# Three transformer layers mixing gated convolution and windowed attention, with feed-forward parts

A Trainium2 kernel in raw Bass, and a series of changes to it. Each change is traced through the code, then its result is given.

Weights arrive as units of 128 by 2048 values in two alternating buffers; the scalar engine rounds each into w_hi, the vector engine forms the remainder in w_lo, and the tensor engine adds three products per chunk into eight PSUM banks. Each unit raises w_rounded, w_split and unit_done once, and evac says that the vector engine has read the unit's banks. In the second layer's attention, a loop of three turns follows the sequence from interleaved: 32 group steps of attention with the 96 chunks of the next group's six query and key units between them. The third layer works through four query tiles, putting each tile's output in bank[6 + t % 2], from which the scalar engine fills mix_hi and the vector engine mix_lo. Ordering between engines is by explicit semaphores, and so are the vector engine's waits on its own earlier instructions.

## The inputs

The reference program's inputs, by name, type and shape:

~~~text
x: float32 [1, 512, 1024]
positions: int32 [1, 512]
mix_norm_pre: float32 [2, 1024]
mix_norm_post: float32 [2, 1024]
ffn_norm_pre: float32 [2, 1024]
ffn_norm_post: float32 [2, 1024]
ffn_w_gate_up: float32 [2, 1024, 5632]
ffn_w_down: float32 [2, 2816, 1024]
conv_w_in: float32 [1, 1024, 3072]
conv_w: float32 [1, 3, 1024]
conv_w_out: float32 [1, 1024, 1024]
kv_norm: float32 [1024]
w_kv: float32 [1024, 6144]
w_q: float32 [1, 1024, 3072]
w_o: float32 [1, 1024, 1024]
mix_pre_g_2: float32 [1024]
mix_post_g_2: float32 [1024]
ffn_pre_g_2: float32 [1024]
ffn_post_g_2: float32 [1024]
w_in_2: float32 [1024, 1792]
conv_dw_2: float32 [31, 512]
conv_dw_b_2: float32 [512]
conv_ln_g_2: float32 [512]
conv_ln_b_2: float32 [512]
w_conv_pw_2: float32 [512, 512]
attn_sinks_2: float32 [8]
rel_bias_2: float32 [32, 8]
w_out_2: float32 [1024, 1024]
w_gate_2: float32 [1024, 2816]
w_up_2: float32 [1024, 2816]
w_down_2: float32 [2816, 1024]
~~~

## The kernel

This version passes the check below. Parts that the changes do not touch are left out, as marked.

~~~python
import math
from contextlib import ExitStack
import numpy as np
import concourse.bass as bass
from concourse import mybir
F32 = mybir.dt.float32
F32R = mybir.dt.float32r
BF16 = mybir.dt.bfloat16
I32 = mybir.dt.int32
ACT = mybir.ActivationFunctionType
ALU = mybir.AluOpType
AX = mybir.AxisListType
P = 128
S = 512
D = 1024
KC = D // P
D_FF = 2816
FC = D_FF // P
HD = 64
HALF = HD // 2
EPS = 1e-6
NEG = -1e30
# ... lines 23 to 25 left out
CB = C2 // P
UNIT = 2048
GROUP = 10
MOVE = 8 * 16
CONV_IN = 0
CONV_OUT = CONV_IN + 12
FFN_A = CONV_OUT + 4
DOWN_A = FFN_A + FC
QKV = DOWN_A + FC // 2
ATT_OUT = QKV + 4 * GROUP
FFN_B = ATT_OUT + 4
DOWN_B = FFN_B + FC
# ... lines 38 to 40 left out
FFN_C = OUT2 + 4
DOWN_C = FFN_C + FC
UNITS = DOWN_C + FC // 2
EV_CONV, EV_FFN_A = 0, 12
EV_QKV = EV_FFN_A + FC
EV_FFN_B = EV_QKV + 36
EV_IN2 = EV_FFN_B + FC
EV_FFN_C = EV_IN2 + 7
G_MIX_PRE, G_MIX_POST, G_FFN_PRE, G_FFN_POST = 0, 16, 32, 48
G_KV = 64
G2_MIX_PRE, G2_MIX_POST, G2_FFN_PRE, G2_FFN_POST = 72, 80, 88, 96
CONVW = 104
INV_FREQ = CONVW + TAPS1 * KC
PCOLS = INV_FREQ + 1
CDW = 0
CDB = CDW + TAPS2 * CB
LNG = CDB + CB
LNB = LNG + CB
SINK = LNB + CB
P2COLS = SINK + 8
POST_GAIN = [None, G_MIX_POST, G_FFN_POST, G_MIX_POST + KC, G_FFN_POST + KC, G2_MIX_POST, G2_FFN_POST]
LAST_ROWS = [None, FFN_A - 1, QKV - 1, FFN_B - 1, IN2 - 1, FFN_C - 1, UNITS - 1]
PI_CLAMP = 3.1415925
TWO_PI_1, TWO_PI_2, TWO_PI_3 = 6.28125, 1.9350051879882812e-3, 3.0199159819567528e-7
class SelfOrder:
    def __init__(self, eng, sem):
        self.eng, self.sem, self.n, self.i, self.per = eng, sem, 0, None, 0
    def mark(self, ins):
        ins.then_inc(self.sem, 1)
        self.n += 1
    def value(self, back=0):
        v = self.n - back
        return v if self.i is None else self.per * self.i + v
    def wait(self, back=0):
        self.eng.wait_ge(self.sem, self.value(back))
    def link(self, ins):
        self.mark(ins)
        self.wait()
    def enter(self, i, per):
        self.i, self.per, self.start = i, per, self.n
    def leave(self, turns):
        assert self.n - self.start == self.per, (self.n - self.start, self.per)
        self.i = None
        self.n = self.start + self.per * turns
def run(i, per, v):
    return v if i is None else per * i + v
PAIR_STEPS = (["S0"], ["S1"], ["S2"], ["S3"], ["MAXPERM", "S4"], ["T4", "S5"], ["V4", "T5", "S6"],
              ["V5", "T6", "S7"], ["V6", "T7", "FACTOR"], ["V7", "FACTORPERM"], ["T0"], ["V0", "T1"],
              ["V1", "T2"], ["V2", "T3"], ["V3"], ["OUT"])
ITEM_ORDER = {4: 0, 5: 1, 6: 2, 7: 3, 0: 4, 1: 5, 2: 6, 3: 7}
GROUP_STEPS = [(pair, names) for pair in range(2) for names in PAIR_STEPS]
def interleaved(units, chunks):
    done = 0
    for n, (pair, names) in enumerate(GROUP_STEPS):
        for name in names:
            yield "step", pair, name
        upto = units * chunks * (n + 1) // len(GROUP_STEPS)
        while done < upto:
            yield "chunk", done // chunks, done % chunks
            done += 1
            if done % chunks == 0:
                yield "unit_end", done // chunks - 1, None
def program(nc, x_t, pos, w_all, par, par2, masks, ident_c, zr_c, rel, onehot, skew, out_t):
    ctx = ExitStack()
    with ctx:
        cursor = [-(-nc.sbuf_base // 32) * 32]
        def sb(name, shape, dt=F32, at=None):
            size = int(np.prod(shape[1:])) * (2 if dt == BF16 else 4)
            if at is None:
                at = cursor[0]
                cursor[0] += -(-size // 32) * 32
            assert at + size <= nc.sbuf_usable_end, (name, at + size)
            return nc.alloc_sbuf_tensor_at(name, shape, dt, offset=at)
        def sem(name):
            return ctx.enter_context(nc.semaphore(name))
# ... lines 116 to 163 left out
        ACC, TMP, RQ = 0, 3, 5
# ... lines 165 to 181 left out
        bank = [ctx.enter_context(nc.psum_tensor(f"bank{i}", [P, S], F32)) for i in range(8)]
# ... lines 183 to 210 left out
        mix_ready = sem("mix_ready")
        silu_done = sem("silu_done")
        fff_ready = sem("fff_ready")
        ffhi_done = sem("ffhi_done")
        ff_ready = sem("ff_ready")
        angle_ready = sem("angle_ready")
        trig_done = sem("trig_done")
        rcol_ps = sem("rcol_ps")
        rcol_ready = sem("rcol_ready")
        rope_done = sem("rope_done")
        qk_moved = sem("qk_moved")
        at_scores = sem("at_scores")
        at_negmax = sem("at_negmax")
        at_exp = sem("at_exp")
        at_perm = sem("at_perm")
        at_diff = sem("at_diff")
        at_c0 = sem("at_c0")
        at_cm = sem("at_cm")
        at_scaled = sem("at_scaled")
# ... lines 230 to 264 left out
        PRE_GAIN = [G_MIX_PRE, G_FFN_PRE, None, G_FFN_PRE + KC, G2_MIX_PRE, G2_FFN_PRE]
        def parts_of(u):
            if not QKV <= u < ATT_OUT:
                return [(slice(0, UNIT), None)]
            lam = (u - QKV) % GROUP
            col = G_MIX_PRE + KC if lam < 6 and lam % 2 == 0 else G_KV
            first, chunks = {8: (0, KC // 2), 9: (KC // 2, KC // 2)}.get(lam, (0, KC))
            return [(slice(256 * k, 256 * k + 256), gain(col + first + k)) for k in range(chunks)]
        def gain(col):
            return par_s[:, col:col + 1]
        def pair_count(i, pair, per, n):
            return per * (6 + pair) + n if i is None else run(i, 2 * per, per * pair + n)
        def v_banks(lam):
            return [(bank[2], bank[3]), (bank[0], bank[1]), (bank[4], bank[5])][lam - 6]
        def score_bank(i, it, a):
            return bank[a if i is not None else 2 * (it % 2) + a]
# ... lines 281 to 314 left out
        def _(act):
            order = SelfOrder(act, act_order)
            def round_unit(u, i=None, per=0):
                p = u % 2
                act.wait_ge(w_landed[p], run(i, 8 * per, 16 * (u // 2 + 1)))
                if u >= 2:
                    act.wait_ge(unit_done, run(i, per, u - 1))
                for part, g in parts_of(u):
                    ins = nc.scalar.activation(w_hi[p][:, part], w_raw[p][:, part], ACT.Copy,
                                               scale=1.0 if g is None else g)
                ins.then_inc(w_rounded, 1)
            def rstd(stat, out, width, ready):
                order.link(nc.scalar.activation(out, stat, ACT.Ln, bias=eps_t[:], scale=1.0 / width))
                nc.scalar.activation(out, out, ACT.Exp, scale=-0.5).then_inc(ready, 1)
# ... lines 329 to 372 left out
            def down(u0):
                with act.Fori(0, 4) as i:
                    for l in range(2):
                        round_unit(u0 + l + 2, i, 2)
                for l in (8, 9):
                    if u0 + l + 2 < UNITS:
                        round_unit(u0 + l + 2)
# ... lines 380 to 411 left out
            def attend(pair, name, i):
                def cnt(per, n):
                    return pair_count(i, pair, per, n)
                if name[0] == "S":
                    it = int(name[1])
                    if it == 0:
                        act.wait_ge(at_out, cnt(2, 1))
                    for a in range(2):
                        act.wait_ge(at_scores, cnt(16, 2 * it + a + 1))
                        lo = P if it == 0 else 0
                        src = score_bank(i, it, a)[:, lo:256]
                        if it < 4:
                            act.wait_ge(at_negmax, cnt(12, 2 * it + a + 1))
                            nc.scalar.activation(p0[:, a, it, lo:256], src, ACT.Exp,
                                                 bias=nm0[:, 2 * it + a:2 * it + a + 1]).then_inc(at_exp, 1)
                        else:
                            act.wait_ge(at_negmax, cnt(12, 8 + it - 3))
                            if it > 4:
                                act.wait_ge(at_trans, cnt(16, 2 * (it - 5) + a + 1))
                            n = 2 * (it - 4) + a
                            nc.scalar.activation(pq[:, a, :], src, ACT.Exp, bias=nm[:, n:n + 1]).then_inc(at_exp, 1)
                elif name == "FACTOR":
                    act.wait_ge(at_diff, cnt(1, 1))
                    nc.scalar.activation(c0, cdiff, ACT.Exp).then_inc(at_c0, 1)
                elif name == "V3":
                    for a in range(2):
                        act.wait_ge(at_av, cnt(16, 15 + a))
                        l_rows = slice(HD, P) if a == 0 else slice(0, HD)
                        o_rows = slice(0, HD) if a == 0 else slice(HD, P)
                        nc.scalar.activation(ln_l[o_rows, a, :], bank[6 + a][l_rows, :], ACT.Ln).then_inc(at_rl, 1)
                        act.wait_ge(at_rl, cnt(4, 2 * a + 1))
                        nc.scalar.activation(ln_l[o_rows, a, :], ln_l[o_rows, a, :], ACT.Exp,
                                             scale=-1.0).then_inc(at_rl, 1)
            def move_qk(i, group):
                act.wait_ge(rope_done, run(i, 6, 6 * group + 6))
                for half in range(2):
                    for j in range(4):
                        at = 64 * (j % 2) + 32 * half
                        act.dma_start(qk[at:at + 32, j // 2::2, :],
                                      qk_next[32 * j:32 * j + 32, half::2, :]).then_inc(qk_moved, 16)
# ... lines 452 to 469 left out
            def mix_hi_block(b):
                act.wait_ge(at_out, 2 * b + 3)
                nc.scalar.activation(mix_hi[:, b, :], o_t[:, b, :], ACT.Copy).then_inc(mixhi_done, 1)
            act.wait_ge(qk_moved, MOVE * 4)
            for b in range(6):
                mix_hi_block(b)
# ... lines 476 to 489 left out
            def make_taps(n):
                for b, tap in [shared_taps.pop(0) for _ in range(min(n, len(shared_taps)))]:
                    act.wait_ge(gated, b + 1)
                    w = par2_s[:, CDW + tap * CB + b:CDW + tap * CB + b + 1]
                    src = u2[:, b, tap:tap + S]
                    if tap == 0:
                        nc.scalar.activation(c2[:, b, :], src, ACT.Identity, scale=w,
                                             bias=par2_s[:, CDB + b:CDB + b + 1]).then_inc(tap_made, 1)
                    else:
                        if tap > 2 or b:
                            act.wait_ge(tap_added, (TAPS2 - 1) * b + tap - 2 if tap > 2 else (TAPS2 - 1) * b)
                        nc.scalar.activation(tap_out[tap % 2][:], src, ACT.Copy, scale=w).then_inc(tap_made, 1)
            act.wait_ge(par2_loaded, 16)
            for l in range(7):
# ... lines 504 to 511 left out
            def exponentials(t):
                lo = P if t == 0 else 0
                act.wait_ge(b_negmax, t + 1)
                x = p2s[t % 2]
                for hh in range(8):
                    nc.scalar.activation(x[:, hh, lo:256], x[:, hh, lo:256], ACT.Exp,
                                         bias=nm2s[t % 2][:, hh:hh + 1],
                                         accum_out=l2s[t % 2][:, hh:hh + 1]).then_inc(b_exp, 1)
                nc.scalar.activation(es2s[t % 2], es2s[t % 2], ACT.Exp).then_inc(b_exp, 1)
            exponentials(0)
            for t in range(4):
                lo = P if t == 0 else 0
                if t < 3:
                    exponentials(t + 1)
                act.wait_ge(rl2_ready, t + 1)
                x = p2s[t % 2]
                for hh in range(8):
                    act.wait_ge(b_exp, 9 * t + hh + 1)
                    nc.scalar.activation(x[:, hh, lo:256], x[:, hh, lo:256], ACT.Copy,
                                         scale=rl2[:, hh:hh + 1]).then_inc(b_prob, 1)
                make_taps(4)
                act.wait_ge(b_av, t + 1)
                nc.scalar.activation(mix_hi[:, 0:4, t * P:(t + 1) * P],
                                     bank[6 + t % 2][:].rearrange("p (b c) -> p b c", b=4),
                                     ACT.Copy).then_inc(mixhi_done, 1)
            make_taps(2 * TAPS2)
            act.wait_ge(ln_sum, 1)
            nc.scalar.activation(work[:, 4, :], bank[0][:], ACT.Copy, scale=1.0 / C2).then_inc(ln_mean, 1)
            for b in range(CB):
                act.wait_ge(ln_cent, b + 1)
                nc.scalar.activation(work[:, b, :], c2[:, b, :], ACT.Square).then_inc(ln_sq, 1)
            act.wait_ge(ln_var, 1)
            rstd(bank[1][:], work[:, 5, :], C2, ln_r)
            for b in range(CB):
# ... lines 546 to 548 left out
            for b in range(CB):
                act.wait_ge(z_done, b + 1)
                nc.scalar.activation(x_hi[:, b, :], c2[:, b, :], ACT.Copy).then_inc(zhi_done, 1)
            act.wait_ge(unit_done, PW2 + 1)
            for m in range(4):
                nc.scalar.activation(mix_hi[:, 4 + m, :], bank[m][:], ACT.Copy).then_inc(mixhi_done, 1)
            round_unit(PW2 + 2)
            for l in range(3):
# ... lines 557 to 563 left out
        def _(dve):
            order = SelfOrder(dve, dve_order)
            v = nc.vector
            def rest_unit(u, i=None, per=0):
                p = u % 2
                dve.wait_ge(w_rounded, run(i, per, u + 1))
                for part, g in parts_of(u):
                    hi = w_hi[p][:, part].bitcast(F32)
                    if g is None:
                        ins = v.tensor_tensor(w_lo[p][:, part], w_raw[p][:, part], hi, ALU.subtract)
                    else:
                        ins = v.scalar_tensor_tensor(w_lo[p][:, part], w_raw[p][:, part], g, hi,
                                                     ALU.mult, ALU.subtract)
                ins.then_inc(w_split, 1)
# ... lines 578 to 586 left out
            def xadd(t, m):
                if m < 1:
                    return
                dve.wait_ge(xsq_done, KC * t + m + 1)
                if m > 1:
                    dve.wait_ge(xacc_done, 7 * t + m - 1)
                v.tensor_tensor(work[:, ACC, :], work[:, ACC, :], work[:, 1 + m % 2, :], ALU.add).then_inc(xacc_done, 1)
            def post_norm(t):
                last = LAST_ROWS[t]
                for m in range(KC):
                    if m < KC - 1:
                        dve.wait_ge(y_done, 7 * (t - 1) + m + 1)
                    else:
                        dve.wait_ge(unit_done, last + 1)
                    v.tensor_copy(y[:, m, :], bank[m][:]).then_inc(y_copied, 1)
                    if m >= 2:
# ... lines 603 to 610 left out
            def residual(t, m):
                order.link(v.scalar_tensor_tensor(work[:, TMP + m % 2, :], y[:, m, :], gain(POST_GAIN[t] + m),
                                                  work[:, RQ, :], ALU.mult, ALU.mult))
                v.tensor_tensor(h[:, m, :], h[:, m, :], work[:, TMP + m % 2, :], ALU.add).then_inc(h_ready, 1)
# ... lines 615 to 629 left out
            def scaled(dst, src, r=None):
                return v.tensor_tensor(dst, src, r_pre[:] if r is None else r, ALU.mult)
            def banks_of(l):
                n = 2 * ((l + 2) % 4)
                return bank[n], bank[n + 1]
# ... lines 635 to 664 left out
            def down(u0):
                with dve.Fori(0, 4) as i:
                    for l in range(2):
                        rest_unit(u0 + l + 2, i, 2)
                for l in (8, 9):
                    if u0 + l + 2 < UNITS:
                        rest_unit(u0 + l + 2)
# ... lines 672 to 695 left out
            for l in range(12):
# ... lines 697 to 708 left out
                elif l % 3 == 1:
# ... lines 710 to 716 left out
                    dve.wait_ge(evac, l + 1)
                    order.wait()
                    for tap in range(TAPS1):
                        for m in range(2):
# ... lines 721 to 724 left out
                            else:
                                order.wait(1)
                                ins = v.scalar_tensor_tensor(cv[:, m, :], src, w, cv[:, m, :], ALU.mult, ALU.add)
                            order.mark(ins)
                else:
                    if g3:
                        dve.wait_ge(mixhi_done, 2 * g3)
                    for m in range(2):
                        ins = scaled(cg[:, m, :], b[m][:])
                        if m:
                            ins.then_inc(evac, 1)
                        else:
                            order.mark(ins)
                    order.wait()
                    dve.wait_ge(evac, l + 1)
                    for m in range(2):
                        v.tensor_tensor(cg[:, m, :], cg[:, m, :], cv[:, m, :], ALU.mult).then_inc(mixf_ready, 1)
                    for m in range(2):
                        c = 2 * g3 + m
                        dve.wait_ge(mixhi_done, c + 1)
                        v.tensor_tensor(mix_lo[:, c, :], cg[:, m, :], mix_hi[:, c, :].bitcast(F32),
                                        ALU.subtract).then_inc(mix_ready, 1)
                if l:
                    rest_unit(l + 2)
# ... lines 749 to 755 left out
            v.tensor_tensor(cos_t[:], cos_t[:], r_pre[:], ALU.mult)
            order.mark(v.tensor_tensor(sin_t[:], sin_t[:], r_pre[:], ALU.mult))
            dve.wait_ge(rcol_ps, 1)
            v.tensor_copy(r_col[:], bank[2][:, 0:8]).then_inc(rcol_ready, 1)
            v.memset(cm, 0.0).then_inc(at_out, 1)
            for b in range(3):
                order.mark(v.memset(v1s[b][:, :, :, HD:2 * HD], 1.0))
            order.wait()
            dve.wait_ge(rcol_ready, 1)
            def rotate(lam, b, i, group):
                br, is_k = lam // 2, lam % 2
                f = 1.0 if is_k else HD ** -0.5
                dst = [qk_next[:, 4 * br + 2 * is_k + n, :] for n in range(2)]
                if br:
                    dst = [d.rearrange("p (r n) -> p n r", r=4) for d in dst]
                def part(slot, which, table):
                    return v.scalar_tensor_tensor(turned[:, slot, :], b[which][:], f, table[:], ALU.mult, ALU.mult)
                def seen(slot):
                    t_ = turned[:, slot, :]
                    return t_.rearrange("p (n r) -> p n r", r=4) if br else t_
                if group or lam:
                    dve.wait_ge(rope_done, run(i, 6, 6 * group + lam))
                part(0, 0, cos_t)
                order.mark(part(1, 1, sin_t))
                part(2, 1, cos_t)
                part(3, 0, sin_t).then_inc(evac, 1)
                order.wait()
                order.mark(v.tensor_tensor(dst[0], seen(0), seen(1), ALU.subtract))
                dve.wait_ge(evac, run(i, 9, EV_QKV + 9 * group + lam + 1))
                v.tensor_tensor(dst[1], seen(2), seen(3), ALU.add).then_inc(rope_done, 1)
            def take_v(lam, b):
                br = lam - 6
                for t in range(4):
                    src = b[t // 2][:, (t % 2) * 256:(t % 2) * 256 + 256]
                    src = src.rearrange("p (a c d) -> p a c d", a=2, c=2)
                    col = r_col[:, (4 if br == 0 else 0) + t:(4 if br == 0 else 0) + t + 1]
                    dst = v1s[br][:, t, :, :].rearrange("p a (c d) -> p a c d", c=3)[:, :, 0:3:2, :]
                    ins = v.tensor_scalar(dst, src, col, None, ALU.mult)
                ins.then_inc(evac, 1)
            def attend(pair, name, i):
                def cnt(per, n):
                    return pair_count(i, pair, per, n)
                if name[0] == "S" and int(name[1]) < 4:
                    it = int(name[1])
                    lo = P if it == 0 else 0
                    for a in range(2):
                        dve.wait_ge(at_scores, cnt(16, 2 * it + a + 1))
                        v.tensor_reduce(nm0[:, 2 * it + a:2 * it + a + 1], score_bank(i, it, a)[:, lo:256],
                                        AX.X, ALU.max, negate=True).then_inc(at_negmax, 1)
                elif name[0] == "S":
                    it = int(name[1])
                    n = 2 * (it - 4)
                    for a in range(2):
                        dve.wait_ge(at_scores, cnt(16, 2 * it + a + 1))
                        ins = v.tensor_reduce(nm[:, n + a:n + a + 1], score_bank(i, it, a)[:, 0:256],
                                              AX.X, ALU.max, negate=True)
# ... lines 812 to 814 left out
                    if it == 7:
                        dve.wait_ge(at_negmax, cnt(12, 12))
                        v.tensor_tensor(cdiff, nm, nm0r, ALU.subtract).then_inc(at_diff, 1)
                elif name == "MAXPERM":
                    dve.wait_ge(at_perm, cnt(2, 1))
                    order.link(v.tensor_copy(nm0r, bank[4][:, 0:8]))
                elif name[0] == "T":
# ... lines 822 to 824 left out
                    for a in range(2):
# ... lines 826 to 828 left out
                        if it < 4:
# ... lines 830 to 832 left out
                            if c == 1:
                                v.tensor_copy(dst[:, 0], src[:, 0]).then_inc(at_ptcopy, 1)
                            else:
                                v.tensor_copy(dst, src).then_inc(at_ptcopy, 1)
                        else:
                            v.tensor_copy(pt[:, a, :], bank[4 + a][:, 0:256]).then_inc(at_ptcopy, 1)
# ... lines 839 to 845 left out
                elif name == "FACTORPERM":
                    dve.wait_ge(at_perm, cnt(2, 2))
                    order.link(v.tensor_copy(c0n, bank[5][:, 0:8]))
                    for t in range(4):
                        lo = P if t == 0 else 0
                        for a in range(2):
                            dve.wait_ge(at_exp, cnt(16, 2 * t + a + 1))
                            v.tensor_scalar(p0[:, a, t, lo:256], p0[:, a, t, lo:256],
                                            c0n[:, 2 * t + a:2 * t + a + 1], None, ALU.mult).then_inc(at_scaled, 1)
                elif name == "OUT":
                    for a in range(2):
                        dve.wait_ge(at_rl, cnt(4, 2 * a + 2))
                        rows = slice(0, HD) if a == 0 else slice(HD, P)
                        blk = 6 + pair if i is None else 2 * i + pair
                        dst = o_t[rows, blk, :].rearrange("p (n r) -> p r n", r=4)
                        v.tensor_tensor(dst, bank[6 + a][rows, :].rearrange("p (r n) -> p r n", r=4),
                                        ln_l[rows, a, :].rearrange("p (r n) -> p r n", r=4),
                                        ALU.mult).then_inc(at_out, 1)
            for lam in range(GROUP):
                dve.wait_ge(unit_done, QKV + lam + 1)
                if lam < 6:
                    rotate(lam, banks_of(lam), None, 0)
                elif lam != 8:
                    take_v(min(lam, 8), v_banks(min(lam, 8)))
                if 1 <= lam <= 7:
                    rest_unit(QKV + lam + 2)
            with dve.Fori(0, 3) as i:
                order.enter(i, 2 * 6 + 6 * 2)
                u0 = QKV + GROUP
                for lam in range(2):
                    rest_unit(u0 + lam, i, GROUP)
                for kind, x, y_ in interleaved(6, 16):
                    if kind == "step":
                        attend(x, y_, i)
                    elif kind == "unit_end":
                        dve.wait_ge(unit_done, run(i, GROUP, u0 + x + 1))
                        if x == 0:
                            dve.wait_ge(qk_moved, run(i, MOVE, MOVE))
                        rotate(x, (bank[2], bank[3]), i, 1)
                        rest_unit(u0 + x + 2, i, GROUP)
                for lam in range(6, GROUP):
                    dve.wait_ge(unit_done, run(i, GROUP, u0 + lam + 1))
                    if lam != 8:
                        take_v(min(lam, 8), v_banks(min(lam, 8)))
                    if lam < 8:
                        rest_unit(u0 + lam + 2, i, GROUP)
            order.leave(3)
            rest_unit(ATT_OUT)
            rest_unit(ATT_OUT + 1)
            def mix_lo_block(b):
                dve.wait_ge(mixhi_done, KC + b + 1)
                v.tensor_tensor(mix_lo[:, b, :], o_t[:, b, :], mix_hi[:, b, :].bitcast(F32),
                                ALU.subtract).then_inc(mix_ready, 1)
            for b in range(6):
                mix_lo_block(b)
# ... lines 901 to 914 left out
            order.mark(v.tensor_scalar(nsink, par2_s[:, SINK:SINK + 8], -1.0, None, ALU.mult))
            order.wait()
            dve.wait_ge(xr_ready, 5)
            taps = [(tap, 2 + b) for tap in range(TAPS2) for b in range(2)]
            def conv_taps(n):
                for tap, b in [taps.pop(0) for _ in range(min(n, len(taps)))]:
                    w = par2_s[:, CDW + tap * CB + b:CDW + tap * CB + b + 1]
                    src = u2[:, b, tap:tap + S]
                    if tap == 0:
                        ins = v.tensor_scalar(c2[:, b, :], src, w, par2_s[:, CDB + b:CDB + b + 1], ALU.mult, ALU.add)
                    else:
                        order.wait(1)
                        ins = v.scalar_tensor_tensor(c2[:, b, :], src, w, c2[:, b, :], ALU.mult, ALU.add)
                    order.mark(ins)
            for l in range(7):
                dve.wait_ge(unit_done, IN2 + l + 1)
                b = banks_of(l)
                if l in (0, 2):
                    if l:
                        dve.wait_ge(gated, 2)
                    order.mark(scaled(work[:, 0, :], b[0][:]))
                    scaled(work[:, 1, :], b[1][:]).then_inc(evac, 1)
                elif l in (1, 3):
                    scaled(work[:, 2, :], b[0][:])
                    scaled(work[:, 3, :], b[1][:]).then_inc(evac, 1)
                    dve.wait_ge(evac, EV_IN2 + l)
                    order.wait()
                    for m in range(2):
                        dve.wait_ge(sig_done, l + m)
                        ins = v.tensor_tensor(u2[:, l - 1 + m, TAPS2 - 1:TAPS2 - 1 + S], work[:, m, :],
                                              work[:, 4 + m, :], ALU.mult)
                        if l == 1:
                            ins.then_inc(gated, 1)
                        else:
                            order.mark(ins)
# ... lines 950 to 962 left out
                if l >= 3:
                    order.wait()
                    conv_taps(8)
            def logits(t):
                lo = P if t == 0 else 0
                x, nm2 = p2s[t % 2], nm2s[t % 2]
                dve.wait_ge(b_scores, t + 1)
                for n in range(4):
                    ins = v.scalar_tensor_tensor(x[:, 2 * n:2 * n + 2, lo:256],
                                                 bank[n][:].rearrange("p (h k) -> p h k", h=2)[:, :, lo:256],
                                                 HD ** -0.5, bias2[:, 2 * n:2 * n + 2, lo:256], ALU.mult, ALU.add)
                ins.then_inc(b_logits, 1)
                dve.wait_ge(b_logits, t + 1)
                order.link(v.tensor_reduce(nm2, x[:, :, lo:256], AX.X, ALU.max, negate=True))
                order.link(v.tensor_tensor(nm2, nm2, nsink, ALU.min))
                v.tensor_tensor(es2s[t % 2], par2_s[:, SINK:SINK + 8], nm2, ALU.add).then_inc(b_negmax, 1)
            logits(0)
            for t in range(4):
                lo = P if t == 0 else 0
                if t < 3:
                    logits(t + 1)
                conv_taps(6)
                dve.wait_ge(b_exp, 9 * t + 9)
                if t:
                    dve.wait_ge(b_prob, 8 * t)
                order.link(v.tensor_tensor(l2s[t % 2], l2s[t % 2], es2s[t % 2], ALU.add))
                v.reciprocal(rl2, l2s[t % 2]).then_inc(rl2_ready, 1)
                conv_taps(5)
                for rd in range(2):
                    dve.wait_ge(b_trans, 2 * t + rd + 1)
                    if t:
                        dve.wait_ge(b_av, t)
                    for n in range(2):
                        dst = pt2[:, 2 * rd + n, :].rearrange("p (h k) -> p h k", h=2)[:, :, lo:256]
                        v.tensor_copy(dst, bank[4 + n][:].rearrange("p (h k) -> p h k", h=2)[:, :, lo:256])\
                            .then_inc(b_ptcopy, 1)
                dve.wait_ge(mixhi_done, 2 * KC + t + 1)
                cols = slice(t * P, (t + 1) * P)
                v.tensor_tensor(mix_lo[:, 0:4, cols], bank[6 + t % 2][:].rearrange("p (b c) -> p b c", b=4),
                                mix_hi[:, 0:4, cols].bitcast(F32), ALU.subtract).then_inc(mix_ready, 1)
            conv_taps(2 * TAPS2)
            assert not taps
            order.wait()
            v.tensor_copy(st[:, 40:41], st[:, 0:1]).then_inc(conv_ready, 1)
            dve.wait_ge(tap_added, 2 * (TAPS2 - 1))
            dve.wait_ge(ln_mean, 1)
            for b in range(CB):
                v.tensor_tensor(c2[:, b, :], c2[:, b, :], work[:, 4, :], ALU.subtract).then_inc(ln_cent, 1)
            dve.wait_ge(ln_r, 1)
            for b in range(CB):
                dve.wait_ge(ln_cent, b + 1)
                dve.wait_ge(ln_sq, b + 1)
                v.tensor_tensor(c2[:, b, :], c2[:, b, :], work[:, 5, :], ALU.mult).then_inc(ln_scaled, 1)
            for b in range(CB):
                dve.wait_ge(zhi_done, b + 1)
                v.tensor_tensor(x_lo[:, b, :], c2[:, b, :], x_hi[:, b, :].bitcast(F32), ALU.subtract).then_inc(z_ready, 1)
            for m in range(4):
                dve.wait_ge(mixhi_done, 2 * KC + 4 + m + 1)
                v.tensor_tensor(mix_lo[:, 4 + m, :], bank[m][:], mix_hi[:, 4 + m, :].bitcast(F32),
                                ALU.subtract).then_inc(mix_ready, 1)
            rest_unit(PW2 + 2)
            for l in range(3):
# ... lines 1025 to 1030 left out
        def _(pe):
            mm = nc.tensor.matmul
            def products(out, w, hi, lo, start, stop, flip=False, **kw):
                pairs = ((w[0], hi), (w[0], lo), (w[1], hi))
                for n, (a, b) in enumerate(pairs):
                    ins = mm(out, b if flip else a, a if flip else b,
                             start=start and n == 0, stop=stop and n == 2, **kw)
                return ins
            def weights(u, at, n=P):
                return w_hi[u % 2][:, at:at + n], w_lo[u % 2][:, at:at + n]
            def block_of(u, m, b, ks, hi=None, lo=None):
                hi, lo = (x_hi, x_lo) if hi is None else (hi, lo)
                for k in ks:
                    ins = products(b[m][:], weights(u, k * 256 + m * P), hi[:, k, :], lo[:, k, :], k == 0, k == KC - 1)
                return ins
            def banks_of(l):
                n = 2 * ((l + 2) % 4)
                return bank[n], bank[n + 1]
            def unit(u, l, ev, i=None, per=0, hi=None, lo=None):
                pe.wait_ge(w_split, run(i, per, u + 1))
                if l >= 4:
                    pe.wait_ge(evac, run(i, per, ev + l - 3))
                for m in range(2):
                    ins = block_of(u, m, banks_of(l), range(KC), hi, lo)
                ins.then_inc(unit_done, 1)
            def xstat(t):
                pe.wait_ge(xacc_done, 7 * (t + 1))
                mm(bank[3][:], ones[:], work[:, 0, :], start=True, stop=True).then_inc(xstat_done, 1)
            def first_units(t, u):
                early = 5
# ... lines 1061 to 1076 left out
            def ffn(t, u0, ev):
                first_units(t, u0)
                with pe.Fori(0, (FC - 2) // 4) as i:
                    for l in range(2, 6):
                        pe.wait_ge(w_split, run(i, 4, u0 + l + 1))
                        pe.wait_ge(evac, run(i, 4, ev + max(l - 3, 0)))
                        for m in range(2):
                            ins = block_of(u0 + l, m, banks_of(l), range(KC))
                        ins.then_inc(unit_done, 1)
            def rows(u, c, hi, lo, start=False, i=None):
                pe.wait_ge(w_split, run(i, 2, u + 1))
                for kk in range(2):
                    n = 2 * c + kk if i is None else 2 * 2 * i + (2 * c + kk)
                    for m in range(KC):
                        ins = products(bank[m][:], weights(u, kk * D + m * P), hi[:, n, :], lo[:, n, :],
                                       start and kk == 0, False)
                ins.then_inc(unit_done, 1)
            def last_rows(t, u, c, hi, lo):
# ... lines 1095 to 1105 left out
                pe.wait_ge(ysq_done, KC * t)
                mm(bank[0][:], ones[:], work[:, 2, :], start=False, stop=True).then_inc(ystat_done, 1)
            def down(t, u0, ev, base):
                pe.wait_ge(evac, ev)
# ... lines 1110 to 1118 left out
            def projection(t, u0, ev, ready):
                pe.wait_ge(evac, ev)
                for c in range(4):
                    pe.wait_ge(mix_ready, ready[c])
                    if c < 3:
                        rows(u0 + c, c, mix_hi, mix_lo, start=c == 0)
                    else:
                        last_rows(t, u0 + c, c, mix_hi, mix_lo)
            pe.wait_ge(par_loaded, 16 * 7)
            pe.wait_ge(consts_ready, 2)
            pe.wait_ge(casts_ready, 2)
            mm(bank[2][0:8, 0:384], rel_s[0:33, :], onehot_s[0:33, :], start=True, stop=True).then_inc(b_row, 1)
            first_units(0, CONV_IN)
            pe.wait_ge(b_rowcopied, 1)
# ... lines 1133 to 1141 left out
            ins.then_inc(rcol_ps, 1)
            def v_unit(u, lam, i=None, per=0):
                pe.wait_ge(w_split, run(i, per, u + 1))
                b = v_banks(min(lam, 8))
                first, chunks = {8: (0, KC // 2), 9: (KC // 2, KC // 2)}.get(lam, (0, KC))
                for t in range(4):
                    cols = slice(t * P, (t + 1) * P) if lam == 6 else slice(t, S, 4)
                    for n in range(chunks):
                        k = first + n
                        fresh = k == 0 and (lam < 8 or t % 2 == 0)
                        ins = products(b[t // 2][:, (t % 2) * 256:(t % 2) * 256 + 256], weights(u, n * 256, 256),
                                       x_hi[:, k, cols], x_lo[:, k, cols], fresh, k == KC - 1, flip=True,
                                       skip_group_check=lam >= 8)
                ins.then_inc(unit_done, 1)
            def attend(pair, name, i):
                def cnt(per, n):
                    return pair_count(i, pair, per, n)
                if name[0] == "S":
                    it = int(name[1])
                    t = it % 4
                    lo = P if it == 0 else 0
                    depth = 2 if i is None else 1
                    out = [score_bank(i, it, a) for a in range(2)]
                    for a in range(2):
                        if it >= depth:
                            pe.wait_ge(at_exp, cnt(16, 2 * (it - depth) + a + 1))
                        m0 = lo if it < 4 else P
                        mm(out[a][:, lo:256], ident_b[:], mask_b[:, m0:m0 + 256 - lo], start=True, stop=False)
                    parts = [(0, slice((t - 1) * P if t else 0, (t + 1) * P), slice(lo, 256))] if it < 4 else \
                        [(br, slice(t * P, (t + 1) * P), slice((br - 1) * P, br * P)) for br in (1, 2)]
                    for n, (br, keys, cols) in enumerate(parts):
                        for a in range(2):
                            rows_ = slice(HD * a, HD * a + HD)
                            last = n == len(parts) - 1
                            ins = mm(out[a][:, cols], qk[rows_, 4 * br + pair, t * P:(t + 1) * P],
                                     qk[rows_, 4 * br + 2 + pair, keys], start=False, stop=last)
                            if last:
                                ins.then_inc(at_scores, 1)
                elif name[0] == "T":
                    it = int(name[1])
                    k = ITEM_ORDER[it]
                    for a in range(2):
                        if it < 4:
                            pe.wait_ge(at_scaled, cnt(8, 2 * it + a + 1))
                            src = p0[:, a, it, :]
                        else:
                            pe.wait_ge(at_exp, cnt(16, 2 * it + a + 1))
# ... lines 1189 to 1230 left out
                if lam == 3:
                    pe.wait_ge(rcol_ready, 1)
                unit(QKV + lam, lam, EV_QKV)
            for lam in range(6, GROUP):
                pe.wait_ge(evac, EV_QKV + min(lam, 8) - 2)
                v_unit(QKV + lam, lam)
            with pe.Fori(0, 3) as i:
                u0 = QKV + GROUP
                pe.wait_ge(evac, run(i, 9, EV_QKV + 9))
                pe.wait_ge(qk_moved, run(i, MOVE, MOVE))
                for kind, x, y_ in interleaved(6, 16):
                    if kind == "step":
                        attend(x, y_, i)
                    elif kind == "chunk":
                        if y_ == 0:
                            pe.wait_ge(w_split, run(i, GROUP, u0 + x + 1))
                            pe.wait_ge(evac, run(i, 9, EV_QKV + 9 + x))
                        ins = block_of(u0 + x, y_ // KC, (bank[2], bank[3]), [y_ % KC])
                    else:
                        ins.then_inc(unit_done, 1)
                pe.wait_ge(evac, run(i, 9, EV_QKV + 9 + 6))
                v_unit(u0 + 6, 6, i, GROUP)
                pe.wait_ge(at_exp, run(i, 32, 32))
                v_unit(u0 + 7, 7, i, GROUP)
                pe.wait_ge(at_ptcopy, run(i, 32, 32))
                v_unit(u0 + 8, 8, i, GROUP)
                v_unit(u0 + 9, 9, i, GROUP)
            pe.wait_ge(evac, EV_QKV + 36)
            pe.wait_ge(qk_moved, MOVE * 4)
            for pair, names in GROUP_STEPS:
                for name in names:
# ... lines 1262 to 1295 left out
            for t in range(4):
# ... lines 1297 to 1307 left out
                if t >= 2:
                    pe.wait_ge(mix_ready, 2 * KC + t - 1)
                for hh in range(8):
                    if hh % 4 == 0:
# ... lines 1312 to 1338 left out
def columns_unit(w, cols):
    k = w.shape[0] // P
    return w[:, cols].reshape(k, P, len(cols)).transpose(1, 0, 2).reshape(P, -1)
def rows_units(w):
    k = w.shape[0] // (2 * P)
    return list(w.reshape(k, 2, P, w.shape[1]).transpose(0, 2, 1, 3).reshape(k, P, UNIT))
# ... lines 1345 to 1352 left out
    def ffn(gate, up, down):
        for g in range(FC // 2):
            units.append(columns_unit(gate, 256 * g + r256))
            units.append(columns_unit(up, 256 * g + r256))
        units.extend(rows_units(down))
# ... lines 1358 to 1387 left out
def constants():
# ... lines 1389 to 1405 left out
    return masks, ident, zr, onehot, np.tile(inv_freq, 4)[:, None]
def kernel(**inputs):
# ... lines 1408 to 1411 left out
    def cols(x):
        return np.asarray(x).reshape(-1, P).T
# ... lines 1414 to 1417 left out
    par2 = np.concatenate([cols(a["conv_dw_2"]), cols(a["conv_dw_b_2"]), cols(a["conv_ln_g_2"]),
                           cols(a["conv_ln_b_2"]), np.tile(a["attn_sinks_2"][None, :], (P, 1))], 1)
# ... lines 1420 to 1432 left out
    aps = {n: nc.dram_tensor(n, x.shape, mybir.dt.from_np(x.dtype), kind="ExternalInput").ap()
           for n, x in arrays.items()}
    skew = nc.dram_tensor("skew", (8, P, 384), F32, kind="Internal").ap()
    out_t = nc.dram_tensor("out_t", (KC, P, S), F32, kind="ExternalOutput").ap()
# ... lines 1437 to 1440 left out
~~~

## The check

Each version is built for the chip and then run in the instruction-level simulator with its race detector on. The run must end, and the outputs must be finite and agree with the reference within bounds. A version can fail by a data race (a PSUM bank conflict among them), a semaphore race, a deadlock, NaN or inf, wrong values, a read of memory that it has not written, or a refusal by the build. The simulator fills memory that was never written with NaN and refuses most reads of bytes that still belong to an earlier tile.

## Change 1, to the kernel above

~~~diff
--- before.py
+++ after.py
@@ -930,8 +930,6 @@
                 dve.wait_ge(unit_done, IN2 + l + 1)
                 b = banks_of(l)
                 if l in (0, 2):
-                    if l:
-                        dve.wait_ge(gated, 2)
                     order.mark(scaled(work[:, 0, :], b[0][:]))
                     scaled(work[:, 1, :], b[1][:]).then_inc(evac, 1)
                 elif l in (1, 3):
~~~

The change removes the vector engine's wait on gated before work[:, 0, :] and work[:, 1, :] are written again at l == 2. Two things are to be checked: whether the l == 1 multiplies have read work[:, 0, :] and work[:, 1, :] before those writes land, and whether work[:, 4 + m, :] is rewritten only after those multiplies have read it.

At l == 1 two multiplies read work[:, m, :] and work[:, 4 + m, :] into u2, and each carries a single increment, `ins.then_inc(gated, 1)`. At l == 2 the vector engine writes work[:, 0, :] from bank[0] and work[:, 1, :] from bank[1]. The removed line held those writes until gated stood at 2, when both multiplies had completed.

What remains directly in front of them is `dve.wait_ge(unit_done, IN2 + l + 1)`. It counts a tensor engine unit, which takes neither work nor u2 as input. The evac, order and sig_done waits at l == 1 stand before the multiplies and concern what they read. One in-order queue gives issue order, not completion, so the write of work[:, 0, :] is unordered against the first multiply's read.

The vector engine reads work[:, 4 + m, :] behind `dve.wait_ge(sig_done, l + m)`, counts 1 and 2 at l == 1, then 3 and 4 at l == 3, and writes none of it in these turns. The diff removes no line there. The break is at work[:, 0, :], a data race of a write against an earlier read.

Verdict: it fails with a data race.

Result: the version failed with a data race.

~~~text
RaceCondition: Single-core race (core 0)
WRITE(work_82) without proper synchronization with prior op READ(work_82) which is DVE instruction #1469, but this WRITE is only synchronized with DVE instructions through #1468.
Prior Instruction I-4242 : DVE TensorTensor wait:S[sig_done]>=1 out=[dt.float32@u2_78_set+30:[[2176, 128], [1, 512]]] in=[dt.float32@work_82_set:[[3072, 128], [1, 512]], dt.float32@work_82_set+2048:[[3072, 128], [1, 512]]] op=AluOpType.mult  update:S[gated]++1
Current Instruction I-4248 : DVE TensorTensor wait:S[unit_done]>=129 out=[dt.float32@work_82_set:[[3072, 128], [1, 512]]] in=[dt.float32@bank0_set:[[512, 128], [1, 512]], dt.float32@r_pre_83_set:[[512, 128], [1, 512]]] op=AluOpType.mult  update:S[dve_order]++1
~~~

## Change 2, to the kernel above

~~~diff
--- before.py
+++ after.py
@@ -98,6 +98,8 @@
         while done < upto:
             yield "chunk", done // chunks, done % chunks
             done += 1
+            if done % chunks == chunks // 2:
+                yield "half_end", done // chunks, None
             if done % chunks == 0:
                 yield "unit_end", done // chunks - 1, None
 def program(nc, x_t, pos, w_all, par, par2, masks, ident_c, zr_c, rel, onehot, skew, out_t):
@@ -217,6 +219,8 @@
         trig_done = sem("trig_done")
         rcol_ps = sem("rcol_ps")
         rcol_ready = sem("rcol_ready")
+        half_done = sem("half_done")
+        half_read = sem("half_read")
         rope_done = sem("rope_done")
         qk_moved = sem("qk_moved")
         at_scores = sem("at_scores")
@@ -762,26 +766,25 @@
                 order.mark(v.memset(v1s[b][:, :, :, HD:2 * HD], 1.0))
             order.wait()
             dve.wait_ge(rcol_ready, 1)
-            def rotate(lam, b, i, group):
+            def rotate_first(lam, b, i, group):
+                f = 1.0 if lam % 2 else HD ** -0.5
+                if group or lam:
+                    dve.wait_ge(rope_done, run(i, 6, 6 * group + lam))
+                v.scalar_tensor_tensor(turned[:, 0, :], b[0][:], f, cos_t[:], ALU.mult, ALU.mult)
+                return v.scalar_tensor_tensor(turned[:, 3, :], b[0][:], f, sin_t[:], ALU.mult, ALU.mult)
+            def rotate_second(lam, b, i, group):
                 br, is_k = lam // 2, lam % 2
                 f = 1.0 if is_k else HD ** -0.5
                 dst = [qk_next[:, 4 * br + 2 * is_k + n, :] for n in range(2)]
                 if br:
                     dst = [d.rearrange("p (r n) -> p n r", r=4) for d in dst]
-                def part(slot, which, table):
-                    return v.scalar_tensor_tensor(turned[:, slot, :], b[which][:], f, table[:], ALU.mult, ALU.mult)
                 def seen(slot):
                     t_ = turned[:, slot, :]
                     return t_.rearrange("p (n r) -> p n r", r=4) if br else t_
-                if group or lam:
-                    dve.wait_ge(rope_done, run(i, 6, 6 * group + lam))
-                part(0, 0, cos_t)
-                order.mark(part(1, 1, sin_t))
-                part(2, 1, cos_t)
-                part(3, 0, sin_t).then_inc(evac, 1)
-                order.wait()
-                order.mark(v.tensor_tensor(dst[0], seen(0), seen(1), ALU.subtract))
+                v.scalar_tensor_tensor(turned[:, 1, :], b[1][:], f, sin_t[:], ALU.mult, ALU.mult)
+                v.scalar_tensor_tensor(turned[:, 2, :], b[1][:], f, cos_t[:], ALU.mult, ALU.mult).then_inc(evac, 1)
                 dve.wait_ge(evac, run(i, 9, EV_QKV + 9 * group + lam + 1))
+                v.tensor_tensor(dst[0], seen(0), seen(1), ALU.subtract)
                 v.tensor_tensor(dst[1], seen(2), seen(3), ALU.add).then_inc(rope_done, 1)
             def take_v(lam, b):
                 br = lam - 6
@@ -864,24 +867,28 @@
             for lam in range(GROUP):
                 dve.wait_ge(unit_done, QKV + lam + 1)
                 if lam < 6:
-                    rotate(lam, banks_of(lam), None, 0)
+                    rotate_first(lam, banks_of(lam), None, 0)
+                    rotate_second(lam, banks_of(lam), None, 0)
                 elif lam != 8:
                     take_v(min(lam, 8), v_banks(min(lam, 8)))
                 if 1 <= lam <= 7:
                     rest_unit(QKV + lam + 2)
             with dve.Fori(0, 3) as i:
-                order.enter(i, 2 * 6 + 6 * 2)
+                order.enter(i, 2 * 6)
                 u0 = QKV + GROUP
                 for lam in range(2):
                     rest_unit(u0 + lam, i, GROUP)
                 for kind, x, y_ in interleaved(6, 16):
                     if kind == "step":
                         attend(x, y_, i)
+                    elif kind == "half_end":
+                        dve.wait_ge(half_done, run(i, 6, x + 1))
+                        rotate_first(x, (bank[2], bank[3]), i, 1).then_inc(half_read, 1)
                     elif kind == "unit_end":
                         dve.wait_ge(unit_done, run(i, GROUP, u0 + x + 1))
                         if x == 0:
                             dve.wait_ge(qk_moved, run(i, MOVE, MOVE))
-                        rotate(x, (bank[2], bank[3]), i, 1)
+                        rotate_second(x, (bank[2], bank[3]), i, 1)
                         rest_unit(u0 + x + 2, i, GROUP)
                 for lam in range(6, GROUP):
                     dve.wait_ge(unit_done, run(i, GROUP, u0 + lam + 1))
@@ -976,11 +983,18 @@
                 order.link(v.tensor_reduce(nm2, x[:, :, lo:256], AX.X, ALU.max, negate=True))
                 order.link(v.tensor_tensor(nm2, nm2, nsink, ALU.min))
                 v.tensor_tensor(es2s[t % 2], par2_s[:, SINK:SINK + 8], nm2, ALU.add).then_inc(b_negmax, 1)
+            def tile_lo(t):
+                dve.wait_ge(mixhi_done, 2 * KC + t + 1)
+                cols = slice(t * P, (t + 1) * P)
+                v.tensor_tensor(mix_lo[:, 0:4, cols], bank[6 + t % 2][:].rearrange("p (b c) -> p b c", b=4),
+                                mix_hi[:, 0:4, cols].bitcast(F32), ALU.subtract).then_inc(mix_ready, 1)
             logits(0)
             for t in range(4):
                 lo = P if t == 0 else 0
                 if t < 3:
                     logits(t + 1)
+                if t:
+                    tile_lo(t - 1)
                 conv_taps(6)
                 dve.wait_ge(b_exp, 9 * t + 9)
                 if t:
@@ -996,10 +1010,7 @@
                         dst = pt2[:, 2 * rd + n, :].rearrange("p (h k) -> p h k", h=2)[:, :, lo:256]
                         v.tensor_copy(dst, bank[4 + n][:].rearrange("p (h k) -> p h k", h=2)[:, :, lo:256])\
                             .then_inc(b_ptcopy, 1)
-                dve.wait_ge(mixhi_done, 2 * KC + t + 1)
-                cols = slice(t * P, (t + 1) * P)
-                v.tensor_tensor(mix_lo[:, 0:4, cols], bank[6 + t % 2][:].rearrange("p (b c) -> p b c", b=4),
-                                mix_hi[:, 0:4, cols].bitcast(F32), ALU.subtract).then_inc(mix_ready, 1)
+            tile_lo(3)
             conv_taps(2 * TAPS2)
             assert not taps
             order.wait()
@@ -1244,8 +1255,13 @@
                     elif kind == "chunk":
                         if y_ == 0:
                             pe.wait_ge(w_split, run(i, GROUP, u0 + x + 1))
+                            if x:
+                                pe.wait_ge(half_read, run(i, 6, x))
+                        elif y_ == KC and x:
                             pe.wait_ge(evac, run(i, 9, EV_QKV + 9 + x))
                         ins = block_of(u0 + x, y_ // KC, (bank[2], bank[3]), [y_ % KC])
+                    elif kind == "half_end":
+                        ins.then_inc(half_done, 1)
                     else:
                         ins.then_inc(unit_done, 1)
                 pe.wait_ge(evac, run(i, 9, EV_QKV + 9 + 6))
~~~

The change splits rotate into rotate_first and rotate_second, signalled through half_done and half_read at a new half_end event, and moves the tile mix_lo subtraction one turn later as tile_lo. Two things are to be checked: whether block_of rewrites bank[2] and bank[3] only after both rotate halves have read them, and whether bank[6 + t % 2] is rewritten only after tile_lo(t - 2) has read it.

block_of is given `y_ // KC`, so chunks 0 to 7 of a unit fill bank[2] and chunks 8 to 15 fill bank[3]. half_end follows chunk 7, so half_done rises on bank[2]'s last matmul, and matmuls complete in program order. Of the two banks rotate_first reads only b[0] and raises half_read on its second read; rotate_second reads only b[1], after unit_done, and raises evac on its second read.

Unit x then waits for half_read 6i + x at `y_ == 0` and for evac 9i + EV_QKV + 9 + x at `y_ == KC`. Unit x - 1 supplies exactly these counts. Unit 0 has neither wait, but the turn opens with `pe.wait_ge(evac, run(i, 9, EV_QKV + 9))`, which covers every read of these two banks in the group before. Both banks are safe.

mix_ready rises once per tile, to 17 by tile_lo(0) in turn 1 and 18 by tile_lo(1) in turn 2. `pe.wait_ge(mix_ready, 2 * KC + t - 1)` asks for 17 at t == 2, before bank[6], and 18 at t == 3, before bank[7]. tile_lo itself waits on mixhi_done, so the scalar engine's read is finished too.

Verdict: it passes the check.

Result: the version passed the check.

## Change 3, to the kernel above

~~~diff
--- before.py
+++ after.py
@@ -98,6 +98,8 @@
         while done < upto:
             yield "chunk", done // chunks, done % chunks
             done += 1
+            if done % chunks == chunks // 2:
+                yield "half_end", done // chunks, None
             if done % chunks == 0:
                 yield "unit_end", done // chunks - 1, None
 def program(nc, x_t, pos, w_all, par, par2, masks, ident_c, zr_c, rel, onehot, skew, out_t):
~~~

The change makes interleaved yield a half_end event after half of each unit's chunks, and alters none of the loops that consume it. Two things are to be checked: whether unit_done is incremented once per unit in the tensor engine's loop over interleaved, and whether rotate reads bank[2] and bank[3] only after all sixteen chunks of a unit are accumulated.

The tensor engine's loop tests for "step" and "chunk" and sends every other kind to `ins.then_inc(unit_done, 1)` under `else:`. With half_end after chunk 7 and unit_end after chunk 15, unit_done rises twelve times for six units. It enters turn 0 at u0, and unit 0's half_end already makes it u0 + 1.

The vector engine ignores half_end; at unit_end it waits for u0 + 1 when x == 0, which chunk 7 has met. Ninety-six chunks over 32 group steps are three per step, so chunk 15 follows step 5, `["T4", "S5"]`. The vector engine's last news of the tensor engine is at_scores 12 from S5, which precedes chunk 15; the qk_moved wait counts DMAs.

rotate then reads bank[2], which is complete, and with `part(1, 1, sin_t)` reads bank[3], into which chunk 15's three matmuls still write. Nothing orders the two. The Trainium skill (PSUM — Partial Sum Buffer) calls two engines on one bank and quadrant at once a collision. Later waits on unit_done in the loop are short as well; unit 0's comes first.

Verdict: it fails with a data race.

Result: the version failed with a data race.

~~~text
PsumBankConflict: PSUM bank conflict (core 0): DVE READ(bank3) and the earlier PE WRITE(bank3) both use PSUM bank 3, partitions 0-31, and nothing orders them: the earlier instruction is PE instruction #3040 and engine DVE is only synchronized with PE instructions through #3037. Two engines may not access one 2048-byte PSUM bank within the same 32-partition quadrant at the same time, reads included and whether or not their bytes overlap (here partitions 0-127 on PE and 0-127 on DVE): the bank is one single-ported RAM per partition and the hardware does not arbitrate. On trn2 the NEFF runs to completion and NRT reports TRAINIUM_NC_ERROR_TYPE_PSUM_COLLISION (NRT_EXEC_COMPLETED_WITH_ERR, code 1004), a colliding read can return corrupted data and a colliding Activation or DVE write is mostly dropped; measured for every pairing of a PE write, an Activation read or write and a DVE read or write in one block, clean across quadrants and across banks. Order the two with a semaphore wait, or put them on different banks. (neuron-cc's scheduler fences such pairs, in a pass concourse does not run; Tile serializes the accesses to each PSUM bank.)
[cut]
~~~
